# A change to a kernel

A Trainium2 kernel in raw Bass. Each change is traced through the code before it is run; then its result is given, and at the end why.

## The inputs

From the reference program:

~~~python
D_MODEL = 1024
BATCH = 1
SEQ = 256
DEPTH = 2
HEAD_DIM = 64
BRANCH_WIDTH = D_MODEL
N_BRANCH = 3
SSM_INNER = BRANCH_WIDTH
SSM_HEAD_DIM = 64
SSM_HEADS = SSM_INNER // SSM_HEAD_DIM
SSM_GROUPS = 4
SSM_HEADS_PER_GROUP = SSM_HEADS // SSM_GROUPS
SSM_STATE = 128
SSM_CONV_DIM = SSM_INNER + 2 * SSM_GROUPS * SSM_STATE
CONV_WIDTH = 4
SSD_CHUNK = 128
SWA_HEADS = BRANCH_WIDTH // HEAD_DIM
SWA_KV_HEADS = 4
SWA_GROUP = SWA_HEADS // SWA_KV_HEADS
SWA_WINDOW = 128
SWA_BLOCK = 128
FOX_HEADS = BRANCH_WIDTH // HEAD_DIM
FOX_BLOCK = 128
ROPE_THETA = 10000.0
NORM_EPS = 1e-6
IN_SIZES = (SSM_CONV_DIM, SSM_INNER, SSM_HEADS,
            SWA_HEADS * HEAD_DIM, SWA_KV_HEADS * HEAD_DIM, SWA_KV_HEADS * HEAD_DIM, BRANCH_WIDTH,
            FOX_HEADS * HEAD_DIM, FOX_HEADS * HEAD_DIM, FOX_HEADS * HEAD_DIM, FOX_HEADS, BRANCH_WIDTH,
            N_BRANCH * D_MODEL)
N_IN = sum(IN_SIZES)
CTX_LEN = 256
GRID_W = 64
N_Q_HEADS = 8
N_KV_HEADS = 2
WINDOW = 128
N_MOD = 6
def setup_inputs(seed=0):
    out = dict(first_inputs(seed))
    for name, value in second_inputs(seed + 1).items():
        if name != "x":
            out[name + "_2"] = value
    return out
def setup_inputs(seed=0):
    import zlib
    import numpy as np
    out = dict(_drawn_inputs(seed))
    spreads = {}
    factors = {'conv_b': 5.548,
     'sinks': 8.0,
     'ctx_2': 3.284,
     'norm_mix_2': 8.0,
     'norm_ffn_2': 6.566,
     'attn_sink_2': 8.0,
     'pool_scale_2': 8.0}
    for name, (base, spread) in spreads.items():
        noise = np.random.default_rng([zlib.crc32(name.encode()), seed]).standard_normal(out[name].shape)
        drawn = base * np.exp(spread * noise) if base else spread * noise
        out[name] = __import__('jax').numpy.asarray(drawn.astype(out[name].dtype))
    for name, factor in factors.items():
        out[name] = (out[name] * factor).astype(out[name].dtype)
    return out
~~~

## The kernel

This version passes the check below. Parts that the changes do not touch are left out, as marked.

~~~python
from contextlib import ExitStack
import numpy as np
import concourse.bass as bass
from concourse import mybir
F = mybir.dt.float32
R = mybir.dt.float32r
ACT = mybir.ActivationFunctionType
ALU = mybir.AluOpType
AX = mybir.AxisListType
NR = 3
NS = 3
CH = 2048
L = 2
NIN2 = 4352
DFF = 2816
def swa_heads():
    out = []
    for t in range(2):
        for i in range(4):
            out += [8 * t + i, 8 * t + 4 + i]
    return out
def head_cols(heads):
    return np.concatenate([np.arange(64) + 64 * h for h in heads])
SLOTS = np.array([4 * g + i for g in range(4) for i in (0, 2, 1, 3)])
SWA_PERM = head_cols(swa_heads())
LAT_PERM = head_cols([0, 4, 1, 5, 2, 6, 3, 7])
O_XBC, O_ZA, O_DT, O_QB, O_KB, O_VB, O_ZB, O_QC, O_KC, O_VC, O_F, O_ZC, O_G = (
    int(v) for v in np.cumsum([0, 2048, 1024, 16, 1024, 256, 256, 1024, 1024, 1024, 1024, 16, 1024]))
VEC = {}
# ... lines 30 to 33 left out
NV = sum(w for _, w in VEC.values())
CONST = {}
# ... lines 36 to 42 left out
class Core:
    def __init__(self):
        self.q = {k: [] for k in "pvagsd"}
        self.n = {}
        self.seen = {}
    def wait(self, eng, toks):
        for t in toks:
            if t is None:
                continue
            if isinstance(t, list):
                self.wait(eng, t)
                continue
            s, v = t
            if self.seen.get((eng, s), 0) >= v:
                continue
            self.seen[(eng, s)] = v
            self.q[eng].append(("wait", s, v))
    def inc(self, eng, fn, sem, by):
        self.n[sem] = self.n.get(sem, 0) + by
        self.q[eng].append(("op", fn, sem, by))
        return (sem, self.n[sem])
    def op(self, eng, fn, *toks, link=True):
        self.wait(eng, toks)
        if link and self.n.get(eng, 0):
            self.wait(eng, [(eng, self.n[eng])])
        return self.inc(eng, fn, eng, 1)
    def mm(self, mms, *toks):
        self.wait("p", toks)
        for m in mms[:-1]:
            self.q["p"].append(("op", m, None, 0))
        return self.inc("p", mms[-1], "p", 1)
    def run(self, mms, *toks):
        self.wait("p", toks)
        for m in mms:
            self.q["p"].append(("op", m, None, 0))
    def dma(self, eng, out, in_, sem, *toks):
        self.wait(eng, toks)
        return self.inc(eng, lambda e: e.dma_start(out, in_), sem, 16)
def MM(out, a, b, start, stop):
    return lambda e: e.matmul(out, a, b, start=start, stop=stop)
def TR(out, a, i):
    return lambda e: e.transpose(out, a, i)
def tt(out, a, b, op):
    return lambda e: e.tensor_tensor(out, a, b, op)
def stt(out, a, s, b, o0, o1):
    return lambda e: e.scalar_tensor_tensor(out=out, in0=a, scalar=s, in1=b, op0=o0, op1=o1)
def ts(out, a, s1, s2, o0, o1=None):
    if o1 is None:
        return lambda e: e.tensor_scalar(out, a, s1, None, o0)
    return lambda e: e.tensor_scalar(out, a, s1, s2, o0, o1)
def act(out, a, f, **k):
    return lambda e: e.activation(out, a, f, **k)
def cp(out, a):
    return lambda e: e.tensor_copy(out, a)
def rcp(out, a):
    return lambda e: e.reciprocal(out, a)
def rmax(out, a):
    return lambda e: e.reduce_max(out, a, axis=AX.X)
def scan(out, a, b, initial):
    return lambda e: e.tensor_tensor_scan(out=out, data0=a, data1=b, initial=initial, op0=ALU.mult, op1=ALU.add)
def keep(t, pattern, mult, fill):
    return lambda e: e.affine_select(out=t, in_=t, compare_op=ALU.is_ge, fill=fill, base=0, pattern=pattern,
                                     channel_multiplier=mult)
def bc(ap, n):
    return ap.unsqueeze(2).to_broadcast([ap.shape[0], ap.shape[1], n])
class Bank:
    def __init__(self, t):
        self.t = t
        self.free = []
        self.held = False
class Ring:
    def __init__(self, banks):
        self.banks = banks
        self.i = 0
    def get(self):
        b = self.banks[self.i % len(self.banks)]
        self.i += 1
        assert not b.held
        b.held = True
        return b
def release(b, *toks):
    b.free = list(toks)
    b.held = False
class Weights:
    def __init__(self, K, plan, aps):
        self.K, self.plan, self.aps = K, plan, aps
        self.specs = []
        self.rawfree = [[] for _ in range(NR)]
        self.rawowner = [None] * NR
        self.sfree = [[] for _ in range(NS)]
        self.sowner = [None] * NS
        self.dmad, self.split, self.ready = 0, 0, {}
        self.sidx = 0
    def advance(self, i):
        K, a = self.K, self.aps
        n = len(self.plan)
        going = True
        while going:
            going = False
            if self.dmad < n and self.rawowner[self.dmad % NR] is None:
                j = self.dmad
                r = j % NR
                w = self.plan[j][1]
                self.rawowner[r] = j
                t = K.dma("s", a["raw"][r][:, 0:w], a["W"][j, :, 0:w], f"w{r}", self.rawfree[r])
                self.ready[j] = (t,)
                self.dmad += 1
                going = True
            if self.split < self.dmad and self.split <= i + NS - 1:
                j = self.split
                kind, w = self.plan[j][0], self.plan[j][1]
                r = j % NR
                if kind == "raw":
                    self.ready[j] = (self.ready[j][0], r, None)
                    self.split += 1
                    going = True
                elif self.sowner[self.sidx % NS] is None:
                    s = self.sidx % NS
                    self.sidx += 1
                    self.sowner[s] = j
                    t = self.ready[j][0]
                    h = K.op("a", act(a["hi"][s][:, 0:w], a["raw"][r][:, 0:w], ACT.Copy), t, self.sfree[s],
                             link=False)
                    lo = K.op("v", tt(a["lo"][s][:, 0:w], a["raw"][r][:, 0:w], a["hi"][s][:, 0:w].bitcast(F),
                                      ALU.subtract), h, self.sfree[s], link=False)
                    self.ready[j] = ([h, lo], s, s)
                    self.rawfree[r] = [h, lo]
                    self.rawowner[r] = None
                    self.split += 1
                    going = True
    def get(self, kind, w, fn):
        i = len(self.specs)
        self.specs.append((kind, w, fn))
        if self.plan is None:
            return i, 0, []
        self.advance(i)
        t, s, _ = self.ready[i]
        return i, s, (t if isinstance(t, list) else [t])
    def done(self, i, tok):
        if self.plan is None:
            return
        _, s, sp = self.ready[i]
        if sp is None:
            self.rawfree[i % NR] = [tok]
            self.rawowner[i % NR] = None
        else:
            self.sfree[sp] = [tok]
            self.sowner[sp] = None
        self.advance(i + 1)
def wcols(name, idx, cols, rows=None):
    def fn(inp):
        m = inp[name][idx]
        m = m[rows] if rows is not None else m
        m = m[:, cols]
        return m.reshape(-1, 128, m.shape[1]).transpose(1, 0, 2).reshape(128, -1)
    return fn
def small_cols(l):
    def fn(inp):
        m = inp["w_in"][l]
        z = np.zeros((1024, 128), m.dtype)
        z[:, 0:16] = m[:, O_DT:O_DT + 16]
        z[:, 32:48] = m[:, O_F + SLOTS]
        return z.reshape(8, 128, 128).transpose(1, 0, 2).reshape(128, -1)
    return fn
def program(K, W, T):
    gr, sr = Ring(T["gb"]), Ring(T["sb"])
    V, C1, C2 = T["V"], T["C1"], T["C2"]
    X, RB, A, B = T["X"], T["RB"], T["A"], T["B"]
    SM = T["SM"]
    def vec(n, i, k=1):
        return V[:, VEC[n][0] + i:VEC[n][0] + i + k]
    def c1(n, a=0, b=None):
        o, w = CONST[n]
        return C1[:, o + a:o + (w if b is None else b)]
    def c2(n, a=0, b=None):
        o, w = CONST2[n]
        return C2[:, o + a:o + (w if b is None else b)]
    def raw(s):
        return T["raw"][s] if T["raw"] else None
    ident, ones = c1("ident"), c1("ones", 0, 128)
    side = []
    turn = [0, 0]
    def mod_turn():
        turn[0] += 1
        if turn[1] and turn[0] % turn[1] == 0:
            some_mods(1)
    def tick():
        for g in list(side):
            try:
                next(g)
            except StopIteration:
                side.remove(g)
    def drain():
        while side:
            tick()
    def staggered(makers, starts):
        t, live, makers = 0, [], list(zip(starts, makers))
        while live or makers:
            while makers and makers[0][0] <= t:
                live.append(makers.pop(0)[1]())
            for g in list(live):
                try:
                    next(g)
                except StopIteration:
                    live.remove(g)
            t += 1
            yield
    def chunk(kind, w, fn):
        return W.get(kind, w, fn)
    def gemm(fn, nkt, ncol, xh, xl, tw, evac, wt, tiles=None):
        i, s, rd = chunk("split", nkt * ncol, fn)
        hi = T["hi"][s][:, 0:nkt * ncol].rearrange("p (k c) -> p k c", k=nkt)
        lo = T["lo"][s][:, 0:nkt * ncol].rearrange("p (k c) -> p k c", k=nkt)
        nm = ncol // 128 if tiles is None else tiles
        per = 512 // tw
        tok = None
        for m0 in range(0, nm, per):
            b = gr.get()
            ms = list(range(m0, min(nm, m0 + per)))
            mms = []
            for j, m in enumerate(ms):
                o = b.t[:, j * tw:(j + 1) * tw]
                for k in range(nkt):
                    if callable(wt) and m == 0:
                        if mms:
                            K.run(mms, rd, b.free)
                            mms = []
                        K.wait("p", [wt(k)])
                    h_, l_ = hi[:, k, m * 128:(m + 1) * 128], lo[:, k, m * 128:(m + 1) * 128]
                    mms += [MM(o, h_, xh(k), k == 0, False), MM(o, h_, xl(k), False, False),
                            MM(o, l_, xh(k), False, k == nkt - 1)]
            tok = K.mm(mms, rd, None if callable(wt) else wt, b.free)
            if ms[-1] == nm - 1 and nm == ncol // 128:
                W.done(i, tok)
            release(b, *evac(ms, b.t, tok))
        mod_turn()
        tick()
        return i, hi, lo, tok
    def gemm_tok(hi, lo, nkt, c0, nc, xh, xl, tbs, b, wt, rd):
        mms = []
        for j, tb in enumerate(tbs):
            o = b.t[:, j * nc:(j + 1) * nc]
            for k in range(nkt):
                h_, l_ = hi[:, k, c0:c0 + nc], lo[:, k, c0:c0 + nc]
                xh_, xl_ = xh(k)[:, tb * 128:(tb + 1) * 128], xl(k)[:, tb * 128:(tb + 1) * 128]
                mms += [MM(o, xh_, h_, k == 0, False), MM(o, xl_, h_, False, False),
                        MM(o, xh_, l_, False, k == nkt - 1)]
        return K.mm(mms, rd, wt, b.free)
    def split_act(t, hi, lo, *w):
        h = K.op("a", act(hi, t, ACT.Copy), *w)
        return [h, K.op("v", tt(lo, t, hi.bitcast(F), ALU.subtract), h, *w)]
    ld = []
    for n, dst in (("V", V), ("C1", C1), ("C2", C2)):
        ld.append(K.dma("s", dst[:, :], T["d" + n], "c"))
    ld.append(K.dma("s", X[:, :, :, :], T["dX"], "c"))
    cst = [ld[-1]]
    MOD = T["MOD"]
    state = dict(x=[cst] * 8, sqw=None, sqt={})
    C4 = T["C4"][:, :].rearrange("p (k q c) -> p k q c", k=8, q=2)
    cond = SM[:, 0:16].rearrange("p (k c) -> p k c", k=8)
    t_cond = K.op("a", act(SM[:, 0:16], vec("cond", 0, 16), ACT.Silu), cst)
    t_cond = K.op("a", act(C4[:, :, 0, :], cond, ACT.Copy))
    t_cond = K.op("v", tt(C4[:, :, 1, :], cond, C4[:, :, 0, :].bitcast(F), ALU.subtract), t_cond)
    t_mod = []
    def mod_chunk(l, c):
        i, s, rd = chunk("split", CH, wcols("w_mod_2", l, np.arange(c * 256, c * 256 + 256)))
        parts = [T[q][s][:, :].rearrange("p (k c) -> p k c", k=8) for q in ("hi", "lo")]
        b = gr.get()
        mms = [MM(b.t[:, 4 * m:4 * m + 4], q[:, k, m * 128:(m + 1) * 128], C4[:, k, :, :].rearrange("p q c -> p (q c)"),
                  k == 0 and q is parts[0], k == 7 and q is parts[1])
               for m in range(2) for k in range(8) for q in parts]
        t = K.mm(mms, rd, t_cond, b.free)
        W.done(i, t)
        o = MOD[:, l * 96 + 4 * c:l * 96 + 4 * c + 4].rearrange("p (m c) -> p m c", m=2)
        ps = b.t[:, 0:8].rearrange("p (m q c) -> p m q c", m=2, q=2)
        K.op("v", tt(o, ps[:, :, 1, :], bc(vec("b_mod", l * 48 + 2 * c, 2), 2), ALU.add), t, link=False)
        e = K.op("v", tt(o, o, ps[:, :, 0, :], ALU.add))
        release(b, e)
        t_mod[:] = [e]
    mods = [(l, c) for l in range(L) for c in range(24)]
    def some_mods(n):
        for _ in range(n):
            if mods:
                mod_chunk(*mods.pop(0))
    def squares(xs, tw, wt, pool=True):
        acc = T["SQA"][:, 0:tw]
        t = None
        for k in range(8):
            o = acc if k == 0 else T["SQ"][:, (k % 2) * 512:(k % 2) * 512 + tw]
            a_ = K.op("a", act(o, xs(k), ACT.Square), wt(k), state["sqw"] if k == 0 else None,
                      state["sqt"].get(k - 2), [("v", K.n["v"])] if k in (1, 2) and K.n.get("v") else None)
            if k:
                t = K.op("v", tt(acc, acc, o, ALU.add), a_, t)
                state["sqt"][k] = t
            if k % 2:
                yield
        state["sqt"] = {}
        state["sq"] = t
    def rstd(tw):
        b = gr.get()
        tk = K.mm([MM(b.t[:, 0:tw], ones, T["SQA"][:, 0:tw], True, True)], state["sq"], b.free)
        state["sqw"] = tk
        rs = T["RS"][:, 0:tw]
        e = K.op("a", act(rs, b.t[:, 0:tw], ACT.Sqrt, scale=1.0 / 1024, bias=vec("small", 4)), tk,
                 [("v", K.n["v"])])
        release(b, e)
        return rs, K.op("v", rcp(rs, rs), e)
    def norm(xs, scale, shift, H, Lo, tw, war):
        rs, r = rstd(tw)
        out = []
        if shift is None:
            for c in range(4):
                o = T["NT"][:, (c % 2) * 512:(c % 2) * 512 + 512].rearrange("p (k t) -> p k t", k=2)
                for k in range(2):
                    t = K.op("v", stt(o[:, k, :], xs(2 * c + k), scale(2 * c + k, 0), rs, ALU.mult, ALU.mult), r,
                             out[2 * c - 4] if c > 1 else None)
                w = split_act(o, H(2 * c, 2), Lo(2 * c, 2), t, war)
                out += [w, w]
            return out
        for k in range(8):
            o = T["NT"][:, (k % 2) * 512:(k % 2) * 512 + tw]
            t = K.op("v", tt(o, xs(k), rs, ALU.mult), r, out[k - 2] if k > 1 else None)
            for z in range(tw // 256):
                zz = slice(z * 256, z * 256 + 256)
                h = K.op("a", act(H(k)[:, zz], o[:, zz], ACT.Identity, scale=scale(k, z), bias=shift(k, z)), t, war)
            for z in range(tw // 256):
                zz = slice(z * 256, z * 256 + 256)
                K.op("v", ts(o[:, zz], o[:, zz], scale(k, z), shift(k, z), ALU.mult, ALU.add), h)
            v = K.op("v", tt(Lo(k), o, H(k).bitcast(F), ALU.subtract), h, war)
            out.append([h, v])
        return out
    def Ba(o, n):
        return B[:, o:o + n]
    def Aa(o, n):
        return A[:, o:o + n]
    XC = Aa(0, 4096).rearrange("p (m t) -> p m t", m=16)
    QB = Aa(4096, 2048).rearrange("p (m t) -> p m t", m=8)
    KBt = Aa(6144, 512).rearrange("p (m t) -> p m t", m=2)
    VB = Aa(6656, 512).rearrange("p (b c) -> p b c", b=2)
    Gs = Aa(7168, 1024).rearrange("p (s m t) -> p s m t", s=2, m=2)
    QC = Ba(0, 2048).rearrange("p (m t) -> p m t", m=8)
    KC = Ba(2048, 2048).rearrange("p (m t) -> p m t", m=8)
    VC = Ba(4096, 2048).rearrange("p (b c) -> p b c", b=2)
    MG = QC
    HH = RB[:, 0:2048].rearrange("p (k t) -> p k t", k=8)
    HL = RB[:, 2048:4096].rearrange("p (k t) -> p k t", k=8)
    YH = RB[:, 4096:6144].rearrange("p (k t) -> p k t", k=8)
    YL = RB[:, 6144:8192].rearrange("p (k t) -> p k t", k=8)
    hh, hl = (lambda k: HH[:, k, :]), (lambda k: HL[:, k, :])
    yh, yl = (lambda k: YH[:, k, :]), (lambda k: YL[:, k, :])
    hh2, hl2 = (lambda k, n: HH[:, k:k + n, :]), (lambda k, n: HL[:, k:k + n, :])
    T1 = T["T1"]
    ST = T["ST"]
    CU, SP = T["CU"], T["SP"]
    COL = T["COL"]
    def x1(k):
        return X[:, k, 0, :]
    def evac_copy(dst, eng="a", war=()):
        def f(ms, b, tok):
            o = dst(ms)
            n = len(ms)
            src = b[:, 0:n * 256].rearrange("p (m t) -> p m t", m=n)
            if eng == "a":
                return [K.op("a", act(o, src, ACT.Copy), tok, *war)]
            return [K.op("v", cp(o, src), tok, *war)]
        return f
    def attn_group(g, Qt, Kt, Vt, t0, t1, prep, add0, add1, sinks, out, w, PT, key):
        wt = None
        if prep:
            wt = prep()
            yield
            yield
        st = state.get((key, g % 2))
        b0, b1, b2 = sr.get(), sr.get(), sr.get()
# ... lines 417 to 472 left out
        mms = []
# ... lines 474 to 483 left out
        i, s, rd = chunk("split", 1024, small_cols(l))
        hi = T["hi"][s][:, 0:1024].rearrange("p (k c) -> p k c", k=8)
        lo = T["lo"][s][:, 0:1024].rearrange("p (k c) -> p k c", k=8)
        b = gr.get()
        mms = []
# ... lines 489 to 537 left out
    def fox(l, w):
        BC = Aa(4096, 1024).rearrange("p (h t) -> p h t", h=4)
        PT = Ba(6144, 1536).rearrange("p (h c) -> p h c", h=4)
# ... lines 541 to 544 left out
            def prep():
                dd, col = t_small[l]
                src = T["dCU"][l][32 + 4 * g:36 + 4 * g, :].unsqueeze(0).to_broadcast([128, 4, 256])
                bt = K.dma("s", BC, src, "bc", dd, state.get("bcr"), state["xcfree"])
                cq = [COL[:, z * 64 + 32 + 4 * g:z * 64 + 36 + 4 * g] for z in range(2)]
                pr = state.get(("fs", g % 2))
                a_ = K.op("g", tt(t0, bc(cq[0], 128), BC[:, :, 0:128], ALU.subtract), bt, col, pr, state["xcfree"])
                b_ = K.op("g", tt(t1, bc(cq[1], 256), BC[:, :, :], ALU.subtract), bt)
                state["bcr"] = b_
                K.op("g", keep(t0, [[0, 4], [-1, 128]], 1, -1e30), a_)
                return K.op("g", keep(t1[:, :, 128:256], [[0, 4], [-1, 128]], 1, -1e30), b_)
            def out(ps, pv):
                t = K.op("a", act(QC[:, 2 * g:2 * g + 2, :], ps, ACT.Copy), pv)
                state["yo"] = t
                return [t]
# ... lines 560 to 563 left out
    def swa(l, w):
        m0 = c1("mask1", 0, 128).unsqueeze(1).to_broadcast([128, 4, 128])
        m1 = c1("mask1", 128, 384).unsqueeze(1).to_broadcast([128, 4, 256])
        PT = Ba(6144, 1536).rearrange("p (h c) -> p h c", h=4)
# ... lines 568 to 571 left out
            def out(ps, pv):
                t = K.op("a", act(QB[:, 2 * g:2 * g + 2, :], ps, ACT.Copy), pv)
                state["yo"] = t
                return [t]
            def vt(kb, hd):
                o_ = (2 * (g // 2) + hd % 2) * 64
                return VB[:, kb, o_:o_ + 64]
# ... lines 579 to 581 left out
    def ssm(l, w):
# ... lines 583 to 592 left out
        def group(g):
            regs = sets[g % 2]
            pr = prev[g % 2]
            AB = regs["ab"].rearrange("p (h t) -> p h t", h=4)
# ... lines 597 to 606 left out
            CB = regs["cb"].rearrange("p (c t) -> p c t", c=2)
            BT = regs["bt"]
# ... lines 609 to 612 left out
            XD = regs["xd"].rearrange("p (c h d) -> p c h d", c=2, h=4)
# ... lines 614 to 623 left out
            CE = regs["ce"].rearrange("p (h t) -> p h t", h=4)
# ... lines 625 to 632 left out
            XS = regs["xs"].rearrange("p (h d) -> p h d", h=4)
# ... lines 634 to 661 left out
    def zgate(l, off, perm, Y, ytok, dst):
        for c in range(4):
            cols = off + (perm[c * 256:c * 256 + 256] if perm is not None else np.arange(c * 256, c * 256 + 256))
            def evac(ms, b, tok, c=c):
                z = T["Z"][:, (c % 2) * 512:(c % 2) * 512 + 512].rearrange("p (m t) -> p m t", m=2)
                t = K.op("a", act(z, b[:, :].rearrange("p (m t) -> p m t", m=2), ACT.Silu), tok, state.get(("z", c % 2)))
                y = Y[:, 2 * c:2 * c + 2, :]
                v = K.op("v", tt(y, y, z, ALU.mult), t, ytok())
                state[("z", c % 2)] = v
                dst(c, v)
                return [t]
            gemm(wcols("w_in", l, cols), 8, 256, hh, hl, 256, evac, state["h"])
    def gated_proj(l, i, perm, first, ytoks):
        toks = {}
        def gate(c):
            G = Gs[:, c % 2, :, :]
            def eg(ms, b, tok):
                t = None
                for m in range(2):
                    t = K.op("a", act(G[:, m, :], b[:, m * 256:(m + 1) * 256], ACT.Sigmoid,
                                      bias=vec("gate_b", (l * 3 + i) * 8 + 2 * c + m)), tok, state.get(("G", c % 2)),
                             state["foxdone"], link=False)
                toks[c] = t
                return [t]
            gemm(wcols("w_in", l, O_G + i * 1024 + np.arange(c * 256, c * 256 + 256)), 8, 256, hh, hl, 256, eg,
                 state["h"])
        def proj(c):
            G = Gs[:, c % 2, :, :]
            def ep(ms, b, tok):
                ps = b[:, :].rearrange("p (m t) -> p m t", m=2)
                mg = MG[:, 2 * c:2 * c + 2, :]
                if first:
                    v = K.op("v", tt(mg, ps, G, ALU.mult), tok, toks[c], ytoks(), link=False)
                    r = v
                else:
                    r = K.op("v", tt(G, ps, G, ALU.mult), tok, toks[c], link=False)
                    v = K.op("v", tt(mg, mg, G, ALU.add), r)
                state[("G", c % 2)] = v
                state[("mg", c)] = v
                return [r]
# ... lines 702 to 724 left out
    def layer1(l):
# ... lines 726 to 743 left out
        def first(k):
            return ht[k]
        qk = {}
        def qkc(g, hw):
            for off, D in ((O_QC, QC), (O_KC, KC)):
                def ev(ms, b, tok, D=D):
                    t = K.op("a", act(D[:, 2 * g:2 * g + 2, :], b[:, :].rearrange("p (m t) -> p m t", m=2), ACT.Copy), tok, fr,
                             link=False)
                    qk[g] = t
                    return [t]
                gemm(wcols("w_in", l, off + np.arange(g * 256, g * 256 + 256)), 8, 256, hh, hl, 256, ev, hw)
# ... lines 755 to 762 left out
        def evac_conv(c):
            def f(ms, b, tok):
                o = XC[:, 2 * c:2 * c + 2, :]
                vv = None
                for m in range(2):
                    t = 2 * c + m
                    a_ = K.op("a", act(o[:, m, :], b[:, m * 256:(m + 1) * 256], ACT.Identity,
                                       scale=vec("conv_w", (l * 4 + 3) * 16 + t), bias=vec("conv_b", l * 16 + t)), tok,
                              state.get("xcw"), link=False)
                for j in (1, 2, 3):
                    for m in range(2):
                        t = 2 * c + m
                        vv = K.op("v", stt(o[:, m, j:256], b[:, m * 256:(m + 1) * 256 - j], vec("conv_w", (l * 4 + 3 - j) * 16 + t),
                                           o[:, m, j:256], ALU.mult, ALU.add), a_)
                s_ = K.op("a", act(o, o, ACT.Silu), vv)
                state["xc"] = s_
                return [vv]
            return f
        for c in (4, 6, 5, 7, 0, 1, 2, 3):
            gemm(wcols("w_in", l, O_XBC + np.arange(c * 256, c * 256 + 256)), 8, 256, hh, hl, 256, evac_conv(c), h)
        drain()
        state["foxdone"] = [state["yo"], state["pv"]]
        side.append(ssm(l, [state["xc"]]))
        yt = []
        def dst_split(c, v):
            yt.append(split_act(QC[:, 2 * c:2 * c + 2, :], YH[:, 2 * c:2 * c + 2, :], YL[:, 2 * c:2 * c + 2, :],
                                v, state.get("yfree")))
        zgate(l, O_ZC, None, QC, lambda: state["foxdone"], dst_split)
        fr = [state["foxdone"]]
        for c in range(4):
            def er(ms, b, tok, c=c):
                return list(rope_pair(QB[:, 2 * c:2 * c + 2, :], b[:, :].rearrange("p (m t) -> p m t", t=256), tok,
                                      "swap1", lambda i: c1("rope1", 256 * i, 256 * i + 256), 256, fr))[:1]
            gemm(wcols("w_in", l, O_QB + SWA_PERM[c * 256:c * 256 + 256]), 8, 256, hh, hl, 256, er, h)
        def er(ms, b, tok):
            return list(rope_pair(KBt[:, :, :], b[:, :].rearrange("p (m t) -> p m t", t=256), tok,
                                  "swap1", lambda i: c1("rope1", 256 * i, 256 * i + 256), 256, fr))[:1]
        gemm(wcols("w_in", l, O_KB + np.arange(256)), 8, 256, hh, hl, 256, er, h)
        vb = vproj(O_VB, 1, VB, h)
        gated_proj(l, 2, None, True, lambda: yt)
        drain()
        swaw = [vb, state["rope"], state["ssmdone"]]
        state["foxdone"] = [state["foxdone"], state["ssmdone"]]
        side.append(swa(l, swaw))
        toks = []
        ya = {"v": {}}
        def grouped():
            for c in range(4):
                b = sr.get()
                sq = T["Z"][:, (c % 2) * 512:(c % 2) * 512 + 512].rearrange("p (m t) -> p m t", m=2)
                t = K.mm([MM(b.t[:, 0:256], ones, sq[:, m, :], m == 0, m == 1) for m in range(2)], ya["v"][c], b.free)
                state[("z", c % 2)] = t
                t = K.op("a", act(T1[:, c * 256:c * 256 + 256], b.t[:, 0:256], ACT.Copy), t, state.get("rope"), link=False)
                release(b, t)
                if c % 2:
                    rs = T1[:, (c // 2) * 512:(c // 2) * 512 + 512]
                    e = K.op("a", act(rs, rs, ACT.Sqrt, scale=1.0 / 256, bias=vec("small", 4)), t)
                    r = K.op("v", rcp(rs, rs), e)
                    for c_ in (c - 1, c):
                        for m in range(2):
                            r = K.op("v", stt(XC[:, 2 * c_ + m, :], XC[:, 2 * c_ + m, :], vec("ssm_w", l * 8 + 2 * c_ + m),
                                              rs[:, (c_ % 2) * 256:(c_ % 2) * 256 + 256], ALU.mult, ALU.mult), r)
                        toks.append(split_act(XC[:, 2 * c_:2 * c_ + 2, :], YH[:, 2 * c_:2 * c_ + 2, :],
                                              YL[:, 2 * c_:2 * c_ + 2, :], r, state["yfree"]))
                yield
            state["t1a"] = r
        def dst_a(c, v):
            sq = T["Z"][:, (c % 2) * 512:(c % 2) * 512 + 512].rearrange("p (m t) -> p m t", m=2)
            ya["v"][c] = K.op("a", act(sq, XC[:, 2 * c:2 * c + 2, :], ACT.Square), v)
            state[("z", c % 2)] = ya["v"][c]
            if c == 0:
                side.append(grouped())
        zgate(l, O_ZA, None, XC, lambda: state["ssmdone"], dst_a)
        gated_proj(l, 0, None, False, lambda: toks)
        drain()
        state["xcw"] = toks
        state["swadone"] = [state["yo"], state["pv"]]
        yt = []
        def dst_b(c, v):
            yt.append(split_act(QB[:, 2 * c:2 * c + 2, :], YH[:, 2 * c:2 * c + 2, :], YL[:, 2 * c:2 * c + 2, :], v,
                                state["yfree"]))
        zgate(l, O_ZB, SWA_PERM, QB, lambda: state["swadone"], dst_b)
        state["swadone"] = [state["swadone"], yt]
        gated_proj(l, 1, SWA_PERM, False, lambda: yt)
        state["hfree"] = state["yfree"]
        mt = []
        for c in range(4):
            mt.append(split_act(MG[:, 2 * c:2 * c + 2, :], YH[:, 2 * c:2 * c + 2, :], YL[:, 2 * c:2 * c + 2, :],
                                state[("mg", c)], state["yfree"]))
        xt = [None] * 8
        side.append(squares(x1, 256, lambda k: xt[k]))
        for c in range(4):
            def eo(ms, b, tok, c=c):
                xs = X[:, 2 * c:2 * c + 2, 0, :]
                v = K.op("v", tt(xs, b[:, :].rearrange("p (m t) -> p m t", m=2), xs, ALU.add), tok)
                xt[2 * c] = xt[2 * c + 1] = v
                return [v]
            _, _, _, last = gemm(wcols("w_out", l, np.arange(c * 256, c * 256 + 256)), 8, 256, yh, yl, 256, eo,
                                 (lambda k: mt[k // 2]) if c == 0 else mt)
        drain()
        state["yfree"] = last
        state["arena"] = [mt, state["swadone"], last]
        state["x"] = xt
    def plain_norm(scale):
        rs, r = rstd(256)
        return [K.op("v", stt(x1(k), x1(k), scale(k), rs, ALU.mult, ALU.mult), r, link=False) for k in range(8)]
    some_mods(2)
    side.append(squares(x1, 256, lambda k: cst))
    drain()
    turn[1] = 3
    for l in range(L):
        layer1(l)
    turn[1] = 0
    some_mods(100)
    state["x"] = plain_norm(lambda k: vec("fnorm", k))
    H2 = RB[:, 0:4096].rearrange("p (k t) -> p k t", k=8)
    HL2 = RB[:, 4096:8192].rearrange("p (k t) -> p k t", k=8)
    Y2 = RB[:, 8192:12288].rearrange("p (k t) -> p k t", k=8)
    YL2 = RB[:, 12288:16384].rearrange("p (k t) -> p k t", k=8)
    Q2 = Aa(0, 2048).rearrange("p (m t) -> p m t", m=4)
    K2 = Aa(2048, 512)
    V2 = Aa(2560, 512).rearrange("p (b c) -> p b c", b=4)
    UF = Aa(3072, 2048).rearrange("p (b c) -> p b c", b=4)
    M2 = Aa(0, 4096).rearrange("p (k t) -> p k t", k=8)
    G2 = Aa(4096, 2048).rearrange("p (k t) -> p k t", k=4)
    S1S = T["S1S"]
    allx = [state["x"], state["arena"]]
    def modv(l, j, k, z):
        return MOD[:, l * 96 + 2 * (8 * j + k) + z:l * 96 + 2 * (8 * j + k) + z + 1]
    def s1(l, j, nm):
        src = MOD[:, l * 96 + 16 * j:l * 96 + 16 * j + 16].rearrange("p (k z) -> p k z", k=8)
        o = S1S[:, 0:16].rearrange("p (k z) -> p k z", k=8)
        K.op("v", ts(o, src, 1.0, None, ALU.add), t_mod)
        return K.op("v", tt(o, o, bc(vec(nm, l * 8, 8), 2), ALU.mult))
    def x2(k, tw):
        return X[:, k, :, :].rearrange("p z t -> p (z t)")[:, 0:tw]
    s2 = dict(free=allx, h=None, y=None)
    def block2(l):
        last = l == L - 1
        TW = 512
        tw = 256 if last else 512
        nz = tw // 256
        h2 = lambda n: (lambda k: H2[:, k, 0:n])
        l2 = lambda n: (lambda k: HL2[:, k, 0:n])
        y2 = lambda n: (lambda k: Y2[:, k, 0:n])
        yl2 = lambda n: (lambda k: YL2[:, k, 0:n])
        s1(l, 1, "nmix")
        if l == 0:
            side.append(squares(lambda k: x2(k, TW), TW, lambda k: state["x"]))
            drain()
        h = norm(lambda k: x2(k, TW), lambda k, z: S1S[:, 2 * k + z:2 * k + z + 1], lambda k, z: modv(l, 0, k, z),
                 h2(TW), l2(TW), TW, s2["free"])
        fr = s2["free"]
        i, s, rd = chunk("split", CH, wcols("w_in_2", l, np.arange(256)))
        hi = T["hi"][s][:, :].rearrange("p (k c) -> p k c", k=8)
        lo = T["lo"][s][:, :].rearrange("p (k c) -> p k c", k=8)
        b = gr.get()
        mms = []
        for k in range(8):
            K.wait("p", [h[k]])
            mms = [MM(b.t[:, :], hi[:, k, 0:128], h2(512)(k), k == 0, False),
                   MM(b.t[:, :], hi[:, k, 0:128], l2(512)(k), False, False),
                   MM(b.t[:, :], lo[:, k, 0:128], h2(512)(k), False, k == 7)]
            tok = K.mm(mms, rd, b.free)
        def rope2(dst, ps, tok, both):
            c = sr.get()
            raw_ = T1[:, 0:256]
            t = K.op("a", act(raw_, ps[:, 0:256], ACT.Copy), tok, state.get("rope"))
            if both:
                t = K.op("a", act(dst[:, 256:512], ps[:, 256:512], ACT.Copy), tok, fr)
            pm = K.mm([MM(c.t[:, 0:256], c1("ropesw"), raw_, True, True)], t, c.free)
            tmp = T1[:, 512:768]
            v = K.op("v", tt(tmp, c.t[:, 0:256], c2("rope2", 256, 512), ALU.mult), pm)
            release(c, v)
            K.op("v", tt(raw_, raw_, c2("rope2", 0, 256), ALU.mult))
            v = K.op("v", tt(dst[:, 0:256], raw_, tmp, ALU.add), fr)
            state["rope"] = v
            return [t, v]
        rt = rope2(K2, b.t, tok, True)
        kt = list(rt)
        release(b, *rt)
        b = gr.get()
        tok = gemm_tok(hi, lo, 8, 128, 128, h2(512), l2(512), (0, 1, 2, 3), b, h, rd)
        W.done(i, tok)
        v = K.op("a", act(V2[:, :, :], b.t[:, :].rearrange("p (b c) -> p b c", b=4), ACT.Copy), tok, fr)
        release(b, v)
        kt.append(v)
        uft = []
        for c in range(2):
            i, s, rd = chunk("split", CH, wcols("w_in_2", l, 768 + np.arange(c * 256, c * 256 + 256)))
            hi = T["hi"][s][:, :].rearrange("p (k c) -> p k c", k=8)
            lo = T["lo"][s][:, :].rearrange("p (k c) -> p k c", k=8)
            for z in range(nz):
                b = gr.get()
                tok = gemm_tok(hi, lo, 8, 0, 256, h2(512), l2(512), (2 * z, 2 * z + 1), b, h, rd)
                if z == nz - 1:
                    W.done(i, tok)
                v = K.op("a", act(UF[:, 2 * z:2 * z + 2, c * 256:c * 256 + 256],
                                  b.t[:, :].rearrange("p (b c) -> p b c", b=2), ACT.Copy), tok, fr)
                release(b, v)
                uft.append(v)
        qt = []
        for c in range(2):
            def eq(ms, b, tok, c=c):
                out = []
                for j, m in enumerate(ms):
                    out += rope2(Q2[:, 2 * c + m, :], b[:, j * tw:(j + 1) * tw], tok, not last)
                qt.extend(out)
                return out
            gemm(wcols("w_in_2", l, 256 + LAT_PERM[c * 256:c * 256 + 256]), 8, 256, h2(tw), l2(tw), tw, eq, h)
        yfree = s2["free"]
        yt = []
        PW = c2("poolw").rearrange("p (j l d) -> p j l d", j=2, l=2)
        PM = Aa(5120, 2048).rearrange("p (b g t) -> p b g t", b=2, g=4)
# ... lines 977 to 1005 left out
        DF = Aa(7168, 1024).rearrange("p (b t) -> p b t", b=2)
# ... lines 1007 to 1025 left out
        SS = Aa(5120, 3072).rearrange("p (s c) -> p s c", s=6)
# ... lines 1027 to 1030 left out
        def unit(q, r, nk, koff, mask, skc):
# ... lines 1032 to 1035 left out
            S = SS[:, s, 0:nk]
# ... lines 1037 to 1107 left out
                    def eg(ms, b, tok, half=half, c=c, bi=bi):
                        t = None
                        for j, m in enumerate(ms):
                            t = K.op("a", act(G2[:, 2 * c + m, 0:tw], b[:, j * tw:(j + 1) * tw], ACT.Sigmoid), tok,
                                     s2.get("g2"), attn_done)
                        s2["gt"] = t
                        return [t]
# ... lines 1115 to 1134 left out
        def xadd(j, k, ps, tok):
            r = []
            for z in range(nz):
                xs = X[:, k, z, :]
                r.append(K.op("v", stt(xs, ps[:, z * 256:z * 256 + 256], modv(l, j, k, z), xs, ALU.mult, ALU.add), tok))
            xt[k] = r
            return r
        olast = None
        side.append(squares(lambda k: x2(k, tw), tw, lambda k: xt[k]))
        for c in range(4):
            def eo(ms, b, tok, c=c):
                r = []
                for j, m in enumerate(ms):
                    r += xadd(2, 2 * c + m, b[:, j * tw:(j + 1) * tw], tok)
                return r
            _, _, _, olast = gemm(wcols("w_out_2", l, np.arange(c * 256, c * 256 + 256)), 8, 256, h2(tw), l2(tw), tw, eo,
                                    (lambda k: mt[k]) if c == 0 else mt)
        drain()
        s1(l, 4, "nffn")
        h = norm(lambda k: x2(k, tw), lambda k, z: S1S[:, 2 * k + z:2 * k + z + 1], lambda k, z: modv(l, 3, k, z),
                 h2(tw), l2(tw), tw, [olast, mt])
        VT = Aa(0, 2048).rearrange("p (s m t) -> p s m t", s=2, m=2)
        GT = Aa(2048, 2048).rearrange("p (s m t) -> p s m t", s=2, m=2)
# ... lines 1158 to 1160 left out
        def down(g):
            nt = min(4, 22 - 4 * g)
            yv = (g % 2) * 4
            for half in range(2):
                def ed(ms, b, tok, half=half):
                    r = []
                    for j, m in enumerate(ms):
                        r += xadd(5, half * 4 + m, b[:, j * tw:(j + 1) * tw], tok)
                    return r
                _, _, _, t = gemm(wcols("w_down_2", l, np.arange(half * 512, half * 512 + 512),
                                        np.arange(g * 512, g * 512 + nt * 128)), nt, 512,
                                  lambda k: Y2[:, yv + k, 0:tw], lambda k: YL2[:, yv + k, 0:tw], tw, ed, af[g])
                dn[g] = t
                dlast[0] = t
        for pr in range(11):
# ... lines 1176 to 1178 left out
            for vg in range(2):
                dstt = (VT, GT)[vg]
                def ec(ms, b, tok, vg=vg, dstt=dstt):
                    out = []
                    def parts(j, m):
                        t_ = vg * 22 + 2 * pr + m
                        return (b[:, j * tw:(j + 1) * tw].rearrange("p (z t) -> p z t", t=256),
                                dstt[:, p2, m, 0:tw].rearrange("p (z t) -> p z t", t=256),
                                lambda q: vec("conv2", (l * 3 + q) * 44 + t_))
                    for j, m in enumerate(ms):
                        ps, o, cw = parts(j, m)
                        a_ = K.op("a", act(o, ps, ACT.Copy, scale=cw(1)), tok, s2.get(("f", vg, p2)), mt)
                    for j, m in enumerate(ms):
                        ps, o, cw = parts(j, m)
                        K.op("v", stt(o[:, :, 1:256], ps[:, :, 0:255], cw(0), o[:, :, 1:256], ALU.mult, ALU.add), a_)
                        v = K.op("v", stt(o[:, :, 0:255], ps[:, :, 1:256], cw(2), o[:, :, 0:255], ALU.mult, ALU.add))
                        out.append(v)
                        if vg == 1:
                            a2 = K.op("a", act(dstt[:, p2, m, 0:tw], dstt[:, p2, m, 0:tw], ACT.Silu), v)
                            v2 = K.op("v", tt(VT[:, p2, m, 0:tw], VT[:, p2, m, 0:tw], dstt[:, p2, m, 0:tw], ALU.mult), a2)
                            yi = (g % 2) * 4 + 2 * p2 + m
                            sa = split_act(VT[:, p2, m, 0:tw], Y2[:, yi, 0:tw], YL2[:, yi, 0:tw], v2,
                                           dn.get(g - 2), olast)
                            af.setdefault(g, []).append(sa)
                            s2[("f", 0, p2)] = sa
                            s2[("f", 1, p2)] = v2
                    return [out[-1]]
                gemm(wcols("w_up_2", l, vg * DFF + np.arange(pr * 256, pr * 256 + 256)), 8, 256, h2(tw), l2(tw), tw, ec,
                     (lambda k: h[k]) if pr == 0 and vg == 0 else h)
            if p2 == 1 and g >= 1:
                down(g - 1)
        down(4)
        side.append(squares(lambda k: x2(k, tw), tw, lambda k: xt[k]))
        down(5)
        drain()
        state["x"] = xt
        s2["free"] = [dlast[0], s2[("f", 0, 0)], s2[("f", 0, 1)], xt]
    for l in range(L):
        block2(l)
    out = plain_norm(lambda k: vec("nfin", k))
    o = K.dma("s", T["out"], X[:, :, 0, :], "o", out)
    K.wait("s", [o, state["cu"][1]])
def make_plan():
    class Fake:
        def __getattr__(self, n):
            return Fake()
        def __call__(self, *a, **k):
            return Fake()
        def __getitem__(self, i):
            return Fake()
        def __iter__(self):
            return iter([Fake()] * 2)
        @property
        def shape(self):
            return (128, 2)
    T = {k: Fake() for k in ("V", "C1", "C2", "X", "RB", "A", "B", "SM", "raw", "hi", "lo", "dV", "dC1", "dC2", "dC3", "dX",
                             "MOD", "SQ", "SQA", "RS", "NT", "T1", "ST", "CU", "SP", "COL", "CF", "INI", "dCU", "Z", "S1S", "C4", "out")}
    T["gb"], T["sb"] = [Bank(Fake()) for _ in range(4)], [Bank(Fake()) for _ in range(4)]
    W = Weights(None, None, None)
    program(Core(), W, T)
    return W.specs
def build(nc, plan, d):
    with ExitStack() as ctx:
        def sb(name, shape, dt=F):
            return ctx.enter_context(nc.sbuf_tensor("t_" + name, shape, dt))
        T = {}
        T["raw"] = [sb(f"raw{i}", [128, CH]) for i in range(NR)]
        T["hi"] = [sb(f"hi{i}", [128, CH], R) for i in range(NS)]
        T["lo"] = [sb(f"lo{i}", [128, CH], R) for i in range(NS)]
        T["X"] = sb("X", [128, 8, 2, 256])
        base = nc.sbuf_base
        T["RB"] = sb("RB", [128, 16384], R)
        assert nc.sbuf_base == base + 65536
        T["B"] = nc.alloc_sbuf_tensor_at("t_B", [128, 8192], F, offset=base + 32768)
        T["V"] = sb("V", [128, NV])
        T["C1"] = sb("C1", [128, NC1])
        T["C2"] = sb("C2", [128, NC2])
        T["SM"] = sb("SM", [128, 48])
        T["MOD"] = sb("MOD", [128, 192])
        T["C4"] = sb("C4", [128, 32], R)
        T["S1S"] = sb("S1S", [128, 16])
        T["RS"] = sb("RS", [128, 512])
        T["SQA"] = sb("SQA", [128, 512])
        T["NT"] = sb("NT", [128, 1024])
        T["Z"] = T["SQ"] = T["NT"]
        T["T1"] = T1 = sb("T1", [128, 1280])
        T["ST"] = sb("ST", [128, 128])
        T["CU"] = sb("CU", [64, 256])
        T["SP"] = sb("SP", [64, 256])
        T["CF"] = sb("CF", [128, 1])
        T["INI"] = sb("INI", [128, 1])
        T["COL"] = sb("COL", [128, 256])
        T["A"] = sb("A", [128, 8192])
        ps = [ctx.enter_context(nc.psum_tensor(f"ps{i}", [128, 512], F)) for i in range(8)]
        T["gb"] = [Bank(p) for p in ps[0:4]]
        T["sb"] = [Bank(p) for p in ps[4:8]]
        T["dCU"] = [nc.dram_tensor(f"cu_scratch{l}", (64, 256), F, kind="Internal").ap() for l in range(L)]
        T["dV"], T["dC1"], T["dC2"], T["dC3"], T["dX"], T["out"] = d["V"], d["C1"], d["C2"], d["C3"], d["X"], d["out"]
        K = Core()
        W = Weights(K, plan, {"raw": T["raw"], "hi": T["hi"], "lo": T["lo"], "W": d["W"]})
        program(K, W, T)
        sems = {s: ctx.enter_context(nc.semaphore("s_" + s)) for s in K.n}
        blk = ctx.enter_context(nc.Block())
        def play(e, k):
            for it in K.q[k]:
                if it[0] == "wait":
                    e.wait_ge(sems[it[1]], it[2])
                else:
                    i = it[1](e)
                    if it[2] is not None:
                        i.then_inc(sems[it[2]], it[3])
        @blk.sync
        def _(e):
            play(e, "s")
        @blk.tensor
        def _(e):
            play(e, "p")
        @blk.vector
        def _(e):
            play(e, "v")
        @blk.scalar
        def _(e):
            play(e, "a")
        @blk.gpsimd
        def _(e):
            play(e, "g")
def constants():
    f = np.float32
    c1 = np.zeros((128, NC1), f)
    def put(c, tab, n, v):
        o, w = tab[n]
        c[:, o:o + w] = v.reshape(128, w)
    put(c1, CONST, "ident", np.eye(128, dtype=f))
    put(c1, CONST, "ones", np.ones((128, 128), f))
    p = np.arange(128)
    sw = np.zeros((128, 128), f)
    sw[p ^ 32, p] = 1
# ... lines 1316 to 1318 left out
    put(c1, CONST, "ropesw", sw)
    pos = np.arange(256, dtype=f)
    inv = (f(10000.0) ** (-np.arange(0, 64, 2, dtype=f) / f(64))).astype(f)
    ang = (pos[:, None] * inv[None, :]).astype(f)
    cos, sin = np.cos(ang).astype(f).T, np.sin(ang).astype(f).T
# ... lines 1324 to 1329 left out
    c2 = np.zeros((128, NC2), f)
    row, col = (np.arange(256) // 64).astype(f), (np.arange(256) % 64).astype(f)
    inv = (f(10000.0) ** (-np.arange(16, dtype=f) / f(16))).astype(f)
    dd = p % 64
    axis, half, fr = dd // 32, (dd // 16) % 2, dd % 16
# ... lines 1335 to 1339 left out
    for qb in range(2):
        kk = np.arange(256)[None, :]
        rel = kk - (qb * 128 + p[:, None])
        ms.append(np.concatenate([np.where(np.abs(rel) <= 128, 0, neg), np.zeros((128, 256))], axis=1))
    put(c2, CONST2, "mask2", np.concatenate(ms, axis=1).astype(f))
    pm = np.zeros((256, 4, 256), np.float64)
    t = np.arange(256)
    for g, w in enumerate((2, 4, 8, 16)):
        lo, hi = np.clip(t - w // 2, 0, 256), np.clip(t - w // 2 + w, 0, 256)
        for i in range(256):
            pm[lo[i]:hi[i], g, i] = 1.0 / (hi[i] - lo[i])
            pm[i, g, i] -= 1.0
    c3 = np.zeros((128, 3072), f)
# ... lines 1353 to 1364 left out
def kernel(**inputs):
# ... lines 1366 to 1374 left out
    V = np.zeros((128, NV), f)
    def put(n, v):
        o, w = VEC[n]
        V[:, o:o + w] = v
    def cols(a):
        return np.asarray(a).reshape(-1, 128).T
# ... lines 1381 to 1413 left out
    for n, a in (("W", Wd), ("V", V), ("C1", c1), ("C2", c2), ("C3", c3), ("X", np.ascontiguousarray(Xd))):
        arrays[f"in_{n}"] = a
        d[n] = nc.dram_tensor(f"in_{n}", a.shape, mybir.dt.float32, kind="ExternalInput").ap()
    d["out"] = nc.dram_tensor("out_0", (128, 8, 256), mybir.dt.float32, kind="ExternalOutput").ap()
# ... lines 1418 to 1422 left out
~~~

## The check

Each version is built for the chip and then run in the instruction-level simulator with its race detector on. The run must end, and the outputs must be finite and agree with the reference within bounds. A version can fail by a data race, a semaphore race, a deadlock, NaN or inf, wrong values, a read of memory that it has not written, or a refusal by the build. The simulator fills memory that was never written with NaN and refuses most reads of bytes that still belong to an earlier tile. The race detector takes semaphore waits and drains, with what follows from them, as order. Queue order serves between TensorE's matmuls and transposes, except in the row-tile case below; on another engine it does not order a compute instruction's write after an earlier compute instruction's read, whatever the distance. It also counts as data races, when nothing orders them, two engines on one PSUM bank and 32-partition quadrant, reads included; two matmuls from different row tiles of one tiling mode into one bank and quadrant; and two Pool instructions in which different Q7 cores both read or both write the same 16 partitions, the cores being counted from each operand's start partition. A wait on an engine's compute instruction covers its earlier compute instructions. Most reads of SBUF or PSUM bytes last written under another tensor's name are refused, padding included.

## Change 1, to the kernel above

~~~diff
--- before.py
+++ after.py
@@ -163,7 +163,7 @@
                     t = self.ready[j][0]
                     h = K.op("a", act(a["hi"][s][:, 0:w], a["raw"][r][:, 0:w], ACT.Copy), t, self.sfree[s],
                              link=False)
-                    lo = K.op("v", tt(a["lo"][s][:, 0:w], a["raw"][r][:, 0:w], a["hi"][s][:, 0:w].bitcast(F),
+                    lo = K.op("g" if kind == "mod" else "v", tt(a["lo"][s][:, 0:w], a["raw"][r][:, 0:w], a["hi"][s][:, 0:w].bitcast(F),
                                       ALU.subtract), h, self.sfree[s], link=False)
                     self.ready[j] = ([h, lo], s, s)
                     self.rawfree[r] = [h, lo]
@@ -305,20 +305,28 @@
     t_cond = K.op("v", tt(C4[:, :, 1, :], cond, C4[:, :, 0, :].bitcast(F), ALU.subtract), t_cond)
     t_mod = []
     def mod_chunk(l, c):
-        i, s, rd = chunk("split", CH, wcols("w_mod_2", l, np.arange(c * 256, c * 256 + 256)))
+        i, s, rd = chunk("mod", CH, wcols("w_mod_2", l, np.arange(c * 256, c * 256 + 256)))
         parts = [T[q][s][:, :].rearrange("p (k c) -> p k c", k=8) for q in ("hi", "lo")]
         b = gr.get()
-        mms = [MM(b.t[:, 4 * m:4 * m + 4], q[:, k, m * 128:(m + 1) * 128], C4[:, k, :, :].rearrange("p q c -> p (q c)"),
-                  k == 0 and q is parts[0], k == 7 and q is parts[1])
-               for m in range(2) for k in range(8) for q in parts]
-        t = K.mm(mms, rd, t_cond, b.free)
+        t = K.mm([MM(b.t[0:4, 0:256], C4[:, k, :, :].rearrange("p q c -> p (q c)"), q[:, k, :],
+                     k == 0 and q is parts[0], k == 7 and q is parts[1]) for k in range(8) for q in parts],
+                 rd, t_cond, b.free)
         W.done(i, t)
-        o = MOD[:, l * 96 + 4 * c:l * 96 + 4 * c + 4].rearrange("p (m c) -> p m c", m=2)
-        ps = b.t[:, 0:8].rearrange("p (m q c) -> p m q c", m=2, q=2)
-        K.op("v", tt(o, ps[:, :, 1, :], bc(vec("b_mod", l * 48 + 2 * c, 2), 2), ALU.add), t, link=False)
-        e = K.op("v", tt(o, o, ps[:, :, 0, :], ALU.add))
+        e = K.op("a", act(T["MT"][:, :], b.t[0:4, 0:256], ACT.Copy), t, state.get("mtr"), link=False)
         release(b, e)
-        t_mod[:] = [e]
+        def turned():
+            yield
+            b = gr.get()
+            t = K.mm([TR(b.t[:, 4 * m:4 * m + 4], T["MT"][:, m * 128:(m + 1) * 128], ident[0:4, 0:4]) for m in range(2)],
+                     e, b.free)
+            state["mtr"] = t
+            o = MOD[:, l * 96 + 4 * c:l * 96 + 4 * c + 4].rearrange("p (m c) -> p m c", m=2)
+            ps = b.t[:, 0:8].rearrange("p (m q c) -> p m q c", m=2, q=2)
+            K.op("v", tt(o, ps[:, :, 1, :], bc(vec("b_mod", l * 48 + 2 * c, 2), 2), ALU.add), t, link=False)
+            v = K.op("v", tt(o, o, ps[:, :, 0, :], ALU.add))
+            release(b, v)
+            t_mod[:] = [v]
+        side.append(turned())
     mods = [(l, c) for l in range(L) for c in range(24)]
     def some_mods(n):
         for _ in range(n):
@@ -866,14 +874,15 @@
     def plain_norm(scale):
         rs, r = rstd(256)
         return [K.op("v", stt(x1(k), x1(k), scale(k), rs, ALU.mult, ALU.mult), r, link=False) for k in range(8)]
-    some_mods(2)
     side.append(squares(x1, 256, lambda k: cst))
     drain()
     turn[1] = 3
     for l in range(L):
         layer1(l)
     turn[1] = 0
-    some_mods(100)
+    while mods:
+        some_mods(1)
+        drain()
     state["x"] = plain_norm(lambda k: vec("fnorm", k))
     H2 = RB[:, 0:4096].rearrange("p (k t) -> p k t", k=8)
     HL2 = RB[:, 4096:8192].rearrange("p (k t) -> p k t", k=8)
@@ -1232,7 +1241,7 @@
         def shape(self):
             return (128, 2)
     T = {k: Fake() for k in ("V", "C1", "C2", "X", "RB", "A", "B", "SM", "raw", "hi", "lo", "dV", "dC1", "dC2", "dC3", "dX",
-                             "MOD", "SQ", "SQA", "RS", "NT", "T1", "ST", "CU", "SP", "COL", "CF", "INI", "dCU", "Z", "S1S", "C4", "out")}
+                             "MOD", "SQ", "SQA", "RS", "NT", "T1", "ST", "CU", "SP", "COL", "CF", "INI", "dCU", "Z", "S1S", "C4", "MT", "out")}
     T["gb"], T["sb"] = [Bank(Fake()) for _ in range(4)], [Bank(Fake()) for _ in range(4)]
     W = Weights(None, None, None)
     program(Core(), W, T)
@@ -1256,6 +1265,7 @@
         T["SM"] = sb("SM", [128, 48])
         T["MOD"] = sb("MOD", [128, 192])
         T["C4"] = sb("C4", [128, 32], R)
+        T["MT"] = sb("MT", [4, 256])
         T["S1S"] = sb("S1S", [128, 16])
         T["RS"] = sb("RS", [128, 512])
         T["SQA"] = sb("SQA", [128, 512])
~~~

### Trace

1. The hunks, in order.
- `advance`: the `lo` subtract goes to GpSimd ("g") for chunks of kind "mod". It touches `raw[r]`, `hi[s]`, `lo[s]` (float32r) and semaphore "g".
- `mod_chunk`: kind "mod"; 16 matmuls with `C4` stationary into `b.t[0:4, 0:256]`; a ScalarE copy into the new `MT`; a side generator `turned` that takes a second `gr` bank, runs two transposes, then the two vector adds into `MOD`. The token `state["mtr"]` is new.
- `some_mods(2)` is removed; the tail becomes `some_mods(1)` plus `drain()` per chunk.
- `MT` is added to the fake table and allocated as `[4, 256]` fp32.

2. Does kind "mod" pass through `Weights`? For the choice of path `advance` tests only `kind == "raw"`, so "mod" takes the split path. `ready[j] = ([h, lo], s, s)` and `rawfree[r] = [h, lo]` carry the token whatever the engine. The packing of `Wd` in `kernel` is left out; the specs of `make_plan` supply order, width and function there, and `make_plan` runs the same program.

3. Waits of the GpSimd `lo`. It waits on `h` (ScalarE), which waited on DMA token `t` of `w{r}`; the raw read follows the DMA through that chain. The write of `lo[s]` waits on `self.sfree[s]`, the last matmul that read the slot. The next DMA into `raw[r]` waits on `[h, lo]`. The matmuls wait on `rd`, which holds both tokens. These edges are complete.

4. Neighbours on GpSimd. The op has `link=False`, so it can directly follow a `keep` or `tt` of fox's `prep`, or another `lo`, with no wait. The Pool rule concerns different cores on the same 16 partitions. All three operands span partitions 0 to 127 from partition 0, and so do `t0`, `t1`, `BC`, `COL` in the printed `prep` ops, so core k serves the same partitions each time. GpSimd ops inside `ssm` are left out. A later linked op waits on `("g", n)`, which includes the new increments, so the counts stay consistent. Every token names an op already queued in program order, so the wait graph has no cycle.

5. Operand legality. All operands of the GpSimd op are in SBUF. The output is float32r, the inputs fp32; the Trainium skill does not say whether GpSimd may write float32r, so a refusal is a residual risk. The matmul has stationary `C4[:, k]` as [128, 4] float32r, moving `q[:, k, :]` as [128, 256] float32r, output 4 partitions by 256 fp32, 1 KiB in one bank from partition 0. The transposes take `MT[0:4, 128 columns]` and `ident[0:4, 0:4]`, both fp32 from partition 0, and write [128, 4].

6. Values. `CH` = 2048 = 8 × 256. Out[r, n] = Σ C4[p, k, r]·W[p, k, n], with r = (q, c), over hi and lo; one group, `start` at k = 0 hi, `stop` at k = 7 lo. Transpose m puts W column m·128 + p at partition p, columns 4m to 4m+3 in (q c) order. That is the `"p (m q c)"` layout which the adds read. Transposes overwrite their own columns, and the first one's data stays when the second clears the bits.

7. Row tiles. The transposes contract over 4 partitions from partition 0, both the same row tile. The bank is guarded by `b.free` before them and by `release(b, v)` after them.

8. Timing of `turned`. In `gemm` the order is `release`, `mod_turn()`, `tick()`. With `turn[1] = 3`, the third `mod_turn()` issues chunk 0 and appends `turned`; the `tick()` right after it runs it to `yield`. The `tick()` after the fourth `mod_turn()`, or a `drain`, runs the body and sets `state["mtr"]`. Chunk 1 comes at the sixth `mod_turn()`, after that. Its copy into `MT` waits on `state.get("mtr")`, the second transpose; matmuls complete in program order, so both reads are covered. For chunk 0 the token is None and `MT` has no reader yet. The transposes wait on `e`, so `MT` is fully written, all [4, 256], before the first read.

9. Does `gr.get()` in `turned` meet a held bank? It runs inside `tick`, after `gemm` has released its bank; `turned` gets and releases without a yield between. `assert not b.held` could fire only if another side generator holds a `gr` bank across a yield. The printed `attn_group` takes `sr` banks, and the old `mod_chunk` already called `gr.get()` next to each tick. The bodies of `ssm` and `small` are left out.

10. The first bank. `release(b, e)` hands on the ScalarE read of partitions 0 to 3; the next writer waits on `b.free`. Only ScalarE reads that bank between the two writes.

11. The second bank. The first add has `link=False` and waits on `t`; it writes a fresh slice of `MOD`. The second add is linked, so it waits on the first. `release(b, v)` with `v` covers both reads. Each add has one PSUM input. `V` for `b_mod` is ordered through `t`, `e`, the matmuls and `t_cond`, which follows `cst`. `ident` in `C1` is ordered by the same chain.

12. Removal of `some_mods(2)`. It carried waits on `rd`, `t_cond` and `b.free` for chunks that now run later with the same waits. One effect: `norm` calls `rstd`, which uses `K.n["v"]`; the `t_cond` subtract and `squares` have already set it. `squares` waits on `cst` itself. The first weight DMAs are now traced at the first chunk of `layer1`. The `SM[:, 0:16]` read on VectorE precedes later linked vector ops as before; `small` is left out.

13. The tail. `layer1` ends with `drain()` after the last `w_out` gemm, so no `turned` is pending. Each trip then issues a chunk and drains: tick one yields, tick two runs the body. The next copy waits on the fresh `mtr`. If 48 chunks were used up earlier, the loop is empty. `t_mod` ends as the last `v`; `s1` waits on it, and ScalarE's reads of `modv` follow vector tokens issued later. During `block2`, `turn[1]` is 0.

14. Prefetch in the tail. `advance` can split up to `i + 2`, so `w_in_2` chunks are split on VectorE while "mod" ones go to GpSimd; slots rotate by `sidx` with `sfree`, independent of engine.

15. Space. `MT` adds 1024 bytes per partition. Known totals: raw, hi, lo 73728; X 16384; RB 65536; A 32768; SM 192, MOD 768, C4 128, S1S 64, RS 2048, SQA 2048, NT 4096, T1 5120, ST 512, CU 1024, SP 1024, CF and INI 8, COL 1024, together 18056. The sum is 206472, and 207496 with `MT`. `NV`, `NC1`, `NC2` are left out, so the total cannot be formed. The passing code already holds `V`, `C1`, `C2` on top, so the margin is unknown; a refusal is possible, not shown.

16. Weighing. No printed line gives a certain fault. The riskiest new access is the rewrite of `MT` under pending transposes, closed by the wait on `state.get("mtr")`, set before the next chunk in both the interleaved and tail schedules. The remaining risks are at the build: float32r output on GpSimd, the 4-row transpose, SBUF space. The forecast is a pass.

Verdict before the run: it passes the check (chance of passing: 66 in 100).

### Result

The version passed the check.

## Why change 1 passed

A near version failed with a data race:

~~~text
RaceCondition: Single-core race (core 0)
WRITE(t_MT) without proper synchronization with prior op READ(t_MT) which is PE instruction #33, but this WRITE is only synchronized with PE instructions through #32.
Prior Instruction I-1051 :  PE Matmult wait:S[s_a]>=7 out=[dt.float32@ps2_set:[[512, 128], [1, 4]]] in=[dt.float32@t_C1_set:[[1408, 4], [1, 4]], dt.float32@t_MT_set:[[256, 4], [1, 128]]] start_tensor_calc=True stop_tensor_calc=True is_transpose=True tile_size=(32, 128) tile_position=(0, 0) 
Current Instruction I-21295 : ACT Activation out=[dt.float32@t_MT_set:[[256, 4], [1, 256]]] in=[dt.float32@ps1_set:[[512, 4], [1, 256]], 0, 1, 0] func=ActivationFunctionType.Copy  update:S[s_a]++1
~~~

From that version to this one:

~~~diff
--- before.py
+++ after.py
@@ -875,5 +875,4 @@
         rs, r = rstd(256)
         return [K.op("v", stt(x1(k), x1(k), scale(k), rs, ALU.mult, ALU.mult), r, link=False) for k in range(8)]
-    some_mods(2)
     side.append(squares(x1, 256, lambda k: cst))
     drain()
~~~

The weakest place is the single buffer `MT`: each `mod_chunk` rewrites it with a ScalarE copy that has `link=False` and waits only on `t` and `state.get("mtr")`. That token is set in `turned`, after its `yield`, so the copy is safe only if the previous chunk's `turned` has been traced first. The rule comes from the code: a token must exist when the op is traced. During `layer1`, `turn[1] = 3` puts three ticks between chunks and `turned` needs two; in the tail, `drain()` follows each `some_mods(1)`.

The near version kept `some_mods(2)`, which issues two chunks with no tick between. Both copies read `mtr` as None. PE then holds 2 × 16 = 32 matmuls, and the first transpose is #33: I-1051, a transpose reading `t_MT_set` into `ps2_set`. I-21295 copies `ps1_set`, the second chunk's bank, into `MT`, synchronized only through #32, its own `t`. The transpose waits for `S[s_a]>=7`, which by the code's order is the first copy's token, so nothing orders it against the second copy; chunk 0's rows could be overwritten before being transposed.

In the original kernel `some_mods(2)` was safe: no `MT` existed, and each chunk finished its adds and `release(b, e)` inside `mod_chunk`. The pass is a simulator result; the chip is not run.

The trace in hindsight. One supporting clause of step 9 is false: the old `mod_chunk` did not call `gr.get()` next to each tick; through `mod_turn` it did so only at every third turn, and never inside a `drain`. Steps 8 and 13 decided it: `mtr` is set before the next copy in both schedules. Step 12 did not see that removing `some_mods(2)` is what makes step 8 hold; it treated the removal as neutral. The sums of step 15 recount to 18056, 206472 and 207496. The result settles the open doubts for this build and simulator: float32r output from GpSimd, the 4-partition transpose, SBUF space, and the held-bank assert. Steps 2, 4, 9, 12 and 15 rested partly on left-out lines (`kernel`, `ssm`, `small`, `NV`, `NC1`, `NC2`), and step 8's turn numbering on left-out parts of `layer1`.

To carry over. When a change defers the reader of a single staging buffer into a side generator that sets the reuse token later, check every call site of the producer for enough `tick()` or `drain()` calls between two producers, since a token that is still unset or stale orders nothing against the pending read.
